# A change to a kernel

A Trainium2 kernel in raw Bass. Each change is traced through the code before it is run; then its result is given, and at the end why.

## The inputs

From the reference program:

~~~python
D_MODEL = 2048
BATCH = 1
SEQ = 256
DEPTH = 2
DEC_BATCH = 8
DEC_SEQ = 4
PAST_LEN = 2048
PAGE_SIZE = 128
N_MIXERS = 2
N_A_LAYERS = (DEPTH + 1) // 2
N_B_LAYERS = DEPTH // 2
A_HEADS = 8
A_DK = D_MODEL // (2 * A_HEADS)
A_DV = D_MODEL // A_HEADS
A_CHUNK = 64
B_EXPAND = 2
B_DINNER = B_EXPAND * D_MODEL
B_HEADDIM = 64
B_HEADS = B_DINNER // B_HEADDIM
B_GROUPS = 8
B_DSTATE = 128
B_DCONV = 4
B_CONV_DIM = B_DINNER + 2 * B_GROUPS * B_DSTATE
B_CHUNK = 128
D_FF = 5632
FFN_CONV = 3
EPS = 1e-6
kernel_name = 'hybrid_mlstm_mamba2_convffn_step'
F32 = jnp.float32
_drawn_inputs = setup_inputs
def setup_inputs(seed: int = 0) -> dict:
    key = jax.random.key(seed)
    ks = iter(jax.random.split(key, 48))
    def nrm(shape, scale):
        return scale * jax.random.normal(next(ks), shape, F32)
    a_cols = 2 * A_HEADS * A_DK + 2 * A_HEADS * A_DV + 2 * A_HEADS
    b_cols = B_DINNER + B_CONV_DIM + B_HEADS
    i_bias = nrm((N_A_LAYERS, A_HEADS), 0.1)
    f_bias = jnp.linspace(3.0, 6.0, A_HEADS, dtype=F32)[None] + nrm((N_A_LAYERS, A_HEADS), 0.1)
    dt0 = jnp.exp(jax.random.uniform(next(ks), (N_B_LAYERS, B_HEADS), F32, math.log(1e-3), math.log(1e-1)))
    b_dt_bias = dt0 + jnp.log(-jnp.expm1(-dt0))
    b_A_log = jnp.log(jax.random.uniform(next(ks), (N_B_LAYERS, B_HEADS), F32, 1.0, 16.0))
    return {
        'x_prompt': nrm((BATCH, SEQ, D_MODEL), 1.0),
        'x_sample': nrm((DEC_BATCH, DEC_SEQ, D_MODEL), 1.0),
        'state_mlstm_C': nrm((N_A_LAYERS, DEC_BATCH, A_HEADS, A_DK, A_DV), 0.3),
        'state_mlstm_n': nrm((N_A_LAYERS, DEC_BATCH, A_HEADS, A_DK), 0.3),
        'state_mlstm_m': nrm((N_A_LAYERS, DEC_BATCH, A_HEADS), 1.0),
        'state_ssm': nrm((N_B_LAYERS, DEC_BATCH, B_HEADS, B_HEADDIM, B_DSTATE), 0.5),
        'state_ssm_conv': nrm((N_B_LAYERS, DEC_BATCH, B_DCONV - 1, B_CONV_DIM), 1.0),
        'state_ffn_conv': nrm((DEPTH, DEC_BATCH, FFN_CONV - 1, 2 * D_FF), 1.0),
        'norm_mix': 1.0 + nrm((DEPTH, D_MODEL), 0.05),
        'norm_ffn': 1.0 + nrm((DEPTH, D_MODEL), 0.05),
        'norm_final': 1.0 + nrm((D_MODEL,), 0.05),
        'a_w_in': nrm((N_A_LAYERS, D_MODEL, a_cols), D_MODEL ** -0.5),
        'a_b_if': jnp.concatenate([i_bias, f_bias], axis=-1),
        'a_w_out': nrm((N_A_LAYERS, A_HEADS * A_DV, D_MODEL), (A_HEADS * A_DV) ** -0.5),
        'b_w_in': nrm((N_B_LAYERS, D_MODEL, b_cols), D_MODEL ** -0.5),
        'b_conv_w': nrm((N_B_LAYERS, B_DCONV, B_CONV_DIM), B_DCONV ** -0.5),
        'b_conv_b': nrm((N_B_LAYERS, B_CONV_DIM), 0.02),
        'b_dt_bias': b_dt_bias,
        'b_A_log': b_A_log,
        'b_D': 1.0 + nrm((N_B_LAYERS, B_HEADS), 0.1),
        'b_norm_w': 1.0 + nrm((N_B_LAYERS, B_DINNER), 0.05),
        'b_w_out': nrm((N_B_LAYERS, B_DINNER, D_MODEL), B_DINNER ** -0.5),
        'f_w_up': nrm((DEPTH, D_MODEL, 2 * D_FF), D_MODEL ** -0.5),
        'f_conv_w': nrm((DEPTH, FFN_CONV, 2 * D_FF), FFN_CONV ** -0.5),
        'f_conv_b': nrm((DEPTH, 2 * D_FF), 0.02),
        'f_w_down': nrm((DEPTH, D_FF, D_MODEL), D_FF ** -0.5),
    }
def setup_inputs(seed=0):
    import zlib
    import numpy as np
    out = dict(_drawn_inputs(seed))
    spreads = {}
    factors = {'f_conv_b': 3.875}
    for name, (base, spread) in spreads.items():
        noise = np.random.default_rng([zlib.crc32(name.encode()), seed]).standard_normal(out[name].shape)
        drawn = base * np.exp(spread * noise) if base else spread * noise
        out[name] = __import__('jax').numpy.asarray(drawn.astype(out[name].dtype))
    for name, factor in factors.items():
        out[name] = (out[name] * factor).astype(out[name].dtype)
    return out
~~~

## The kernel

This version passes the check below. Parts that the changes do not touch are left out, as marked.

~~~python
from contextlib import ExitStack
import numpy as np
import concourse.bass as bass
from concourse import mybir
F32 = mybir.dt.float32
F32R = mybir.dt.float32r
ACT = mybir.ActivationFunctionType
ALU = mybir.AluOpType
P = 128
D_MODEL = 2048
KT = D_MODEL // P
TP, NB, SL = 256, 8, 4
TS = NB * SL
T = TP + TS
A_HEADS, A_DK, A_DV = 8, 128, 256
B_HEADS, B_GROUPS = 64, 8
# ... lines 17 to 58 left out
class Count:
    def __init__(self, base, *terms):
        self.base, self.terms = base, terms
    def plus(self, n):
        return Count(self.base + n, *self.terms)
    def times(self, n):
        return Count(self.base * n, *[(r, s * n) for r, s in self.terms])
    def add(self, reg, step):
        if isinstance(reg, int):
            return Count(self.base + reg * step, *self.terms)
        return Count(self.base, *self.terms, (reg, step))
    def half(self):
        return Count(self.base // 2, *[(r, s // 2) for r, s in self.terms])
    @property
    def value(self):
        v = self.base
        for r, s in self.terms:
            v = r * s + v
        return v
def wait(eng, sem, count):
    if isinstance(count, int):
        count = Count(count)
    if count.base <= 0:
        return
    eng.wait_ge(sem, count.value)
# ... lines 84 to 100 left out
def trunk(nc, d, o):
    with ExitStack() as ctx:
# ... lines 103 to 118 left out
        fold = sb("fold", [P, TS])
# ... lines 120 to 167 left out
        with ExitStack() as st:
            b_out_hi = sb("b_out_hi", [P, KT, T], F32R, st)
            b_out_lo = sb("b_out_lo", [P, KT, T], F32R, st)
            b_io = sb("b_io", [P, 2, 10, T], F32, st)
# ... lines 172 to 180 left out
            b_ys = sb("b_ys", [P, P], F32, st)
            b_amp = sb("b_amp", [64, 1], F32, st)
            b_fade = sb("b_fade", [P, 32, NB], F32, st)
            b_eas = sb("b_eas", [P, 64], F32, st)
# ... lines 185 to 207 left out
        ps = ctx.enter_context(nc.psum_tensor("ps", [P, 8, 512], F32))
        M0, M1, M2, M3 = 4, 5, 6, 7
# ... lines 210 to 244 left out
        b_cbx, b_cbx_out, b_xt_out, b_xs, b_xs_out, b_bmask, b_cbm, b_dlog, b_dexp, b_wts, b_xwr = map(sem, (
            "b_cbx", "b_cbx_out", "b_xt_out", "b_xs", "b_xs_out", "b_bmask", "b_cbm", "b_dlog", "b_dexp",
            "b_wts", "b_xwr"))
        gb_faded, gb_spread, b_cmr, b_yraw, b_ysr, b_gsum = map(sem, (
            "gb_faded", "gb_spread", "b_cmr", "b_yraw", "b_ysr", "b_gsum"))
        b_yst, b_decayed, b_sadd, b_spr, b_yg, b_gsq, b_gms, b_groot, b_gn, b_ghi, b_glo = map(sem, (
# ... lines 251 to 273 left out
        def _(sp):
            def load(c, src, cols):
                wait(sp, w_low, c.plus(-1).times(2))
                sp.dma_start(w_raw[:, c.base % 2, 0:cols], src).then_inc(raw_landed[c.base % 2], 16)
# ... lines 278 to 350 left out
        def _(pe):
            def gemm(c, bank, hi, lo, tiles, first=True, last=True, each=None, at=0, done=True, whole=True):
# ... lines 353 to 355 left out
                for k, t in enumerate(tiles):
# ... lines 357 to 360 left out
                    col = slice((at + k) * P, (at + k + 1) * P)
# ... lines 362 to 369 left out
            def mm(out, lhs, rhs, start=True, stop=True):
                return nc.tensor.matmul(out, lhs, rhs, start=start, stop=stop, skip_group_check=True)
# ... lines 372 to 374 left out
            def norm(k):
                wait(pe, sq_added, KT * (k + 1))
                mm(ps[:, M0, 0:T], mean_mat[:], sumsq[:]).then_inc(mean_ready, 1)
# ... lines 378 to 383 left out
            def turn(out, src):
                return nc.tensor.transpose(out, src, ident[:])
# ... lines 386 to 392 left out
            for t in range(KT):
# ... lines 394 to 396 left out
                col, first, last = slice(t * P, (t + 1) * P), t == 0, t == KT - 1
# ... lines 398 to 422 left out
            def a_mix(u, p, j):
                q, k, v0, v1 = (a_io[:, p, n, :] for n in range(4))
                if j == 0:
# ... lines 426 to 432 left out
                    if u.base > 0:
                        mm(ps[:, M1, 0:T + TS], a_sel[:], a_two[:, 0, :]).then_inc(a_scores, 1)
                    turn_blocks(M2, k)
                    turn_blocks(M3, v0).then_inc(a_kv0, 1)
                    if u.base == 0:
                        pe.wait_ge(ga_done, 1)
                        pe.wait_ge(ga_low, 1)
                        mm(ps[:, M1, 0:T + TS], a_sel[:], a_two[:, 0, :]).then_inc(a_scores, 1)
                if j == 1:
# ... lines 442 to 444 left out
                    mm(ps[:, M3, 0:T], a_sel[:], a_two[:, 1, 0:T]).then_inc(a_v1, 1)
                if j == 2:
# ... lines 447 to 453 left out
                    for e in range(2):
                        ec = slice(e * P, (e + 1) * P)
                        mm(ps[:, M0 + e, 0:TP], a_vt[:, 0, ec], a_prob[:, 0:TP], True, False)
                        mm(ps[:, M0 + e, P:TP], a_vt[:, 1, ec], a_prob[:, TP:TP + P], False, False)
                        mm(ps[:, M0 + e, TP:T], a_vt[:, 2, ec], a_prob[:, TP + P:SC], False, False)
                    wait(pe, a_summed, u.plus(1))
                    mm(ps[:, M2, 0:P], ones[:], a_prob[:, 0:P])
                    mm(ps[:, M2, P:T], ones[:], a_sum[:])
                    wait(pe, a_ysr, u.plus(1))
                    for e in range(2):
                        m = mm(ps[:, M0 + e, TP:T], a_ys[:, e * P:(e + 1) * P], fold[:], False, True)
                    m.then_inc(a_num, 1)
                if j == 3:
                    wait(pe, a_htmp, u.plus(1).times(2))
                    wait(pe, a_vmask, u.plus(1))
                    mm(ps[:, M3, 0:A_DV + 1], a_kw[:, 0, :], a_vt[:, 0, :], True, False)
                    mm(ps[:, M3, 0:A_DV + 1], a_kw[:, 1, :], a_vt[:, 1, :], False, True)
                    mm(ps[:, M3, A_DV + 1:A_DV + 1 + NB], a_kw[:, 2, :], in_batch[:])
                    for n in range(3):
                        mm(ps[:, M0 + n, :], a_k3[:], a_vm[:, 2 * n:2 * n + 2, :]).then_inc(a_cupd, 1)
                if j == 4:
                    wait(pe, a_cadd, u.times(4).plus(1))
                    mm(ps[:, M0, :], a_k3[:], a_vm[:, 6:8, :]).then_inc(a_cupd, 1)
            def a_head(u, p, mixed):
                c = u.times(6)
                for j in range(6):
                    cj = c.plus(C_AIN + j)
                    if mixed is None and j == 3:
                        pe.wait_ge(consts_in, N_CONSTS)
                        gemm(cj, in_bank(cj), hn_hi, hn_lo, range(KT), each=lambda t: norm(0) if t == 2 else None)
                    elif mixed is not None or j > 0:
                        project(cj, c.plus(1 + j - 3) if mixed is not None or j == 5 else Count(0), in_bank(cj))
                    if mixed is not None:
# ... lines 487 to 493 left out
            def out_chunk(c, n0, m, added, hi, lo, tiles, ready=None, ready_at=None):
                for e in range(2):
                    wait(pe, res_added, added.plus(e - 3))
                    gemm(c, (n0 + 2 * m + e) % 4, hi, lo, tiles, at=8 * e, done=e == 1,
                         each=(lambda k: wait(pe, ready, ready_at[k])) if ready is not None and e == 0 else None)
# ... lines 499 to 509 left out
            def ffn(layer, c0, n0, ea0, ed0, k):
# ... lines 511 to 520 left out
                def down_four(h, i, order):
                    for n, (j, q) in enumerate(order):
                        if q == 0:
                            wait(pe, res_added, Count(ed0 + j - 3).add(h, KT).add(i, 4))
                        elif order is FIRST_DOWN and j == 0:
# ... lines 526 to 542 left out
            def gate_columns_b():
                pe.wait_ge(gb_rows, 1)
                for n, row in enumerate((0, 1, 2)):
                    for b in range(3):
                        w = P if b < 2 else TS
                        m = nc.tensor.transpose(ps[0:w, M1 if n < 2 else M2, 192 * (n % 2) + 64 * b:192 * (n % 2) + 64 * b + 64],
                                                b_rows[0:64, row, b * P:b * P + w], ident[0:64, 0:64])
                pe.wait_ge(gb_faded, 1)
                nc.tensor.transpose(ps[:, M2, 192:256], b_xdt[0:64, 0, 0:P], ident[0:64, 0:64])
                pe.wait_ge(gb_spread, 1)
                mm(ps[:, M3, :], mean_mat[0:64, :], b_spread).then_inc(gb_turned, 1)
            def b_mix(u, p, j):
                bT, cT = b_io[:, p, 0, :], b_io[:, p, 1, :]
                if j == 0:
                    wait(pe, b_silu, u.plus(1).times(6))
                    wait(pe, b_groot, u)
                    wait(pe, b_ysr, u.times(4))
                    wait(pe, b_sadd, u.times(8))
                    wait(pe, b_spr, u.times(4))
                    score_blocks(M0, bT, cT)
                    turn_blocks(M1, bT)
                    for k in range(4):
# ... lines 565 to 577 stand in the diff
                    for b in range(NB):
# ... lines 579 to 590 stand in the diff
                    for e, (rows, hc) in enumerate(halves):
# ... lines 592 to 598 stand in the diff
                    wait(pe, b_sadd, u.times(8).plus(2 * k))
                    for half in range(2):
# ... lines 601 to 606 stand in the diff
                    mm(ps[:, M2, 0:T], mean_mat[:], b_io[:, p, 2, :], True, False)
                    wait(pe, b_gsq, u.plus(1).times(4))
                    mm(ps[:, M2, 0:T], mean_mat[:], b_io[:, p, 5, :], False, True).then_inc(b_gms, 1)
            def b_group(u, p, c, mixed, outs=None):
                for j in range(10):
                    if outs is not None:
# ... lines 613 to 616 left out
                        if with_out(p, j):
                            place = OUT_SLOTS[p].index(j)
                            first, second = b_place(u.base - 3 - u.base % 2), b_place(u.base - 2 - u.base % 2)
# ... lines 620 to 628 left out
                    if mixed is not None:
                        if j == 0 and u.base == 1:
# ... lines 631 to 641 left out
            def out_half(c, e, tiles, h, ready=None):
                gemm(c, (N_BIN + 2 * ((c.base - C_BIN) % 2) + e) % 4, *b_out, tiles, h == 0, h == 1, at=8 * e + 4 * h,
# ... lines 644 to 667 left out
            mm(ps[:, M0, 0:T], mean_mat[:], sumsq[:], True, False)
            wait(pe, squared, 5 * KT)
            mm(ps[:, M0, 0:T], mean_mat[:], work[:, 1, :], False, True).then_inc(mean_ready, 1)
        @block.scalar
        def _(act):
# ... lines 673 to 677 left out
            def split_front(c):
                wait(act, raw_landed[c.base % 2], c.half().plus(1).times(16))
                wait(act, front_done, c.plus(-1))
                A(w_hi[:, c.base % 2, 0:FRONT], w_raw[:, c.base % 2, 0:FRONT], ACT.Copy).then_inc(w_high, 1)
            def split_back(c, cols=CH):
                wait(act, chunk_done, c.plus(-1))
                A(w_hi[:, c.base % 2, FRONT:cols], w_raw[:, c.base % 2, FRONT:cols], ACT.Copy).then_inc(w_high, 1)
# ... lines 685 to 687 left out
            def input_high(k, t):
                A(hn_hi[:, t, :], x[:, t, :], ACT.Copy, scale=norm_w[:, k, t:t + 1] if isinstance(t, int)
                  else norm_w[:, k, bass.ds(t, 1)]).then_inc(hn_hi_ready, 1)
            def new_tile(buf, t, added, sq, k):
# ... lines 692 to 694 left out
                if k == 4:
                    at = t.value
                    w = norm_w[:, 4, at:at + 1] if isinstance(at, int) else norm_w[:, 4, bass.ds(at, 1)]
                    A(x[:, at, :], x[:, at, :], ACT.Copy, scale=w).then_inc(y_weighted, 1)
                elif k is not None:
                    input_high(k, t.value)
            def down(c0, tiles_done, sq0, last=False, k=None):
                def pair(i, tail):
                    for j in range(2):
# ... lines 704 to 709 left out
                        if sq0 is not None:
# ... lines 711 to 722 left out
            def gate_part(n):
                cols = slice(n * PART, (n + 1) * PART)
                act.wait_ge(part_in[0][n] if n < 3 else raw_landed[0], 16)
                A(gate_cols(gate_stack(4 * n, 4))[:, :, 0:GATE_COLS], gate_cols(w_raw[:, 0, cols])[:, :, 0:GATE_COLS],
                  ACT.Copy).then_inc(ag_high, 1)
# ... lines 728 to 750 left out
            A(w_hi[:, 0, 0:FRONT], w_raw[:, 0, 0:FRONT], ACT.Copy).then_inc(w_high, 1)
# ... lines 752 to 764 left out
            def gates(j):
                if j == 0:
# ... lines 767 to 770 left out
                    A(a_rows[0:8, 3, :], a_rows[0:8, 2, :], ACT.Exp, scale=-1.0).then_inc(ga_exp, 1)
# ... lines 772 to 774 left out
                if j == 4:
# ... lines 776 to 781 left out
                    A(a_two[0:8, 0, T:T + TS], a_rows[0:8, 8, TP:T], ACT.Copy).then_inc(ga_high, 1)
            def gate_columns():
# ... lines 784 to 788 left out
                A(a_wcol[0:TS, :, 2], cols[0:TS, 1, :, 2], ACT.Copy).then_inc(ga_done, 1)
                act.wait_ge(ga_done, 1)
            def a_post(u, p, j):
                if j >= 4:
                    wait(act, proj_taken, u.times(6).plus(1 + j + 1))
                    A(a_io[:, p, j, :], a_io[:, p, j, :], ACT.Tanh, scale=0.5).then_inc(a_otanh, 1)
            def a_mix(u, p, j):
                h = u.value
                if j == 1:
# ... lines 798 to 809 left out
                    A(a_vt[0:TS, 2, 0:P], ps[0:TS, M3, 2 * P:3 * P], ACT.Copy).then_inc(a_kv0_tok, 1)
                    wait(act, a_dlog, u.plus(1))
                    A(a_dec[:], a_dec[:], ACT.Exp, scale=-1.0).then_inc(a_dexp, 1)
                if j == 2:
# ... lines 814 to 819 left out
                    A(a_em[:], ps[:, M3, 0:T], ACT.Exp, scale=-1.0).then_inc(a_v1_tok, 1)
                if j == 3:
                    for e in range(2):
                        wait(act, a_htmp, u.times(2).plus(e + 1))
                        A(a_out_hi[:, u.times(2).plus(e).value, :], a_h[:, e, :], ACT.Copy).then_inc(a_hhi, 1)
                if j == 4:
# ... lines 826 to 828 left out
                    A(a_cp[:], ps[:, M3, 0:A_DV], ACT.Copy).then_inc(a_cp_ready, 1)
# ... lines 830 to 859 left out
            def ffn(layer, c0, ea0, ed0, k):
                first = 2 * FT * layer
                def half(h):
                    last = layer == 1 and h == 1
                    def pair(i, par, first_pair=False):
                        m = Count(first // 2 + par).add(h, FH).add(i, 2)
                        for j in range(2):
# ... lines 867 to 880 left out
                            A(f_u[:, s, 0:FP - 2], f_pad[:, s, 0:FP - 2], ACT.Identity, bias=w(3),
                              scale=w(0)).then_inc(f_tap0, 1)
                        wait(act, f_prod, m.plus(1))
                        A(act_hi[:, Count(par).add(i, 2).value, :], f_act[:, par, :], ACT.Copy).then_inc(f_ahi, 1)
# ... lines 885 to 897 left out
            def gates_b(j):
                if j == 3:
# ... lines 900 to 903 left out
                    A(b_rows[0:64, 2, :], b_tmp[:, 0, :], ACT.Exp, scale=-1.0).then_inc(gb_exp, 1)
# ... lines 905 to 907 left out
                if j == 6:
                    act.wait_ge(gb_logs, 1)
                    A(b_rows[0:64, 2, :], b_rows[0:64, 2, :], ACT.Exp, scale=-1.0).then_inc(gb_rows, 1)
                    A(b_ea4, b_rows[0:64, 0, TP:T].unsqueeze(1).to_broadcast([64, 4, TS]), ACT.Exp,
                      scale=-1.0).then_inc(gb_faded, 1)
            def gate_columns_b():
                act.wait_ge(gb_turned, 1)
                for n, col in enumerate((b_nac, b_dtc, b_end)):
                    src = ps[:, M1 if n < 2 else M2, 192 * (n % 2):192 * (n % 2) + 192].rearrange(
                        "p (b g h) -> p g b h", b=3, g=B_GROUPS)
                    for b in range(3):
                        w = P if b < 2 else TS
                        A(col[0:w, :, b, :], src[0:w, :, b, :], ACT.Copy, scale=-1.0 if n == 0 else 1.0)
                A(b_eas[:], ps[:, M2, 192:256], ACT.Copy)
                for e in range(2):
                    rows = slice(64 * e, 64 * (e + 1))
                    m = A(b_fade[rows, :, :], ps[rows, M3, :].rearrange("p (m e b) -> p e m b", e=2, b=NB)[:, e, :, :],
                          ACT.Copy, scale=float(D_MODEL))
                m.then_inc(gb_done, 1)
                act.wait_ge(gb_done, 1)
            def b_first_tap(u, p, slot):
# ... lines 929 to 931 left out
                if j < 6:
                    wait(act, b_silu, n)
                    w = lambda tap: b_conv[:, n.value, tap:tap + 1]
                    A(b_u[:, 0:BP - 3], b_pad[:, j % 2, 0:BP - 3], ACT.Identity, bias=w(4), scale=w(0)).then_inc(b_tap0, 1)
                else:
                    wait(act, b_silu, u.times(6).plus(sum(t < 6 for t in B_SLOTS[:slot])))
                    wait(act, b_zready, u.times(4).plus(j - 6))
                    A(b_th[:, 0:T], b_io[:, p, j, :], ACT.Tanh, scale=0.5).then_inc(b_ztanh, 1)
            def b_tanh_of(u, slot):
                j = B_SLOTS[slot]
                if j < 6:
                    wait(act, b_conved, u.times(6).plus(j + 3))
                    wait(act, b_zready, u.times(4).plus(sum(t >= 6 for t in B_SLOTS[:slot])))
                    A(b_th[:, 0:BP - 3], b_u[:, 0:BP - 3], ACT.Tanh).then_inc(b_tanh, 1)
            def samples_high(n):
# ... lines 947 to 952 stand in the diff
                    n = u.times(4).plus(k)
                    wait(act, b_wts, n)
                    wait(act, b_yst, n.times(2))
                    wait(act, b_row_in[k % 2], u.times(2).plus(k // 2 + 1).times(16))
                    for e in range(2):
                        row, col = b_rows[:, 2 * (k % 2) + e, :], lambda b, w: b_nac[0:w, uv, b, 2 * k + e:2 * k + e + 1]
                        A(b_dec[:, e, 0:TP], row[:, 0:TP], ACT.Relu, bias=col(0, P))
                        A(b_dec[:, e, TP:TP + P], row[:, P:TP], ACT.Relu, bias=col(1, P))
                        m = A(b_dec[0:TS, e, TP + P:SC], row[0:TS, TP:T], ACT.Relu, bias=col(2, TS))
                    m.then_inc(b_dlog, 1)
                    wait(act, b_dlog, n.plus(1))
                    A(b_dec[:], b_dec[:], ACT.Exp, scale=-1.0).then_inc(b_dexp, 1)
            def b_mix(u, p, j):
                if j == 1:
                    wait(act, b_cbx, u.plus(1))
                    wait(act, b_yst, u.times(8))
                    wait(act, b_bmask, u)
                    A(b_bt[:, 0:2, :], ps[:, M1, 0:2 * P].rearrange("p (b e) -> p b e", b=2), ACT.Copy)
                    for n in (0, 2):
                        A(b_b3[n * TS:(n + 1) * TS, :], ps[0:TS, M1, 2 * P:3 * P], ACT.Copy)
                    A(b_bt[0:TS, 2, :], ps[0:TS, M1, 2 * P:3 * P], ACT.Copy).then_inc(b_cbx_out, 1)
# ... lines 974 to 991 stand in the diff
                        samples_high(n.plus(1))
                    wait(act, b_yg, n.plus(1))
                    A(b_io[:, p, 2 + k, :], b_io[:, p, 6 + k, :], ACT.Square).then_inc(b_gsq, 1)
            def b_norm_root(u):
                wait(act, b_gms, u.plus(1))
                A(b_r[:], ps[:, M2, 0:T], ACT.Sqrt, bias=eps[:, 0:1]).then_inc(b_groot, 1)
            def b_norm_tiles(u, p, tiles=range(4)):
                for k in tiles:
                    wait(act, b_gn, u.times(4).plus(k + 1))
                    A(b_out_hi[:, b_place(u.base) + k, :], b_io[:, p, 6 + k, :], ACT.Copy).then_inc(b_ghi, 1)
            def b_group(u, p, c, mixed, outs=False):
                for j in range(10):
                    cj = c.plus(in_place(p, j) if outs else j)
                    split_front(cj.plus(2))
                    if mixed is not None:
                        b_decays(mixed, j)
                    if j > 0:
# ... lines 1009 to 1014 stand in the diff
                        split(cj.plus(3))
                    if mixed is not None and j < 9:
                        b_mix(mixed, 1 - p, j + 1)
                    if mixed is None:
# ... lines 1019 to 1021 left out
                if mixed is not None:
                    b_norm_root(mixed)
            b_group(Count(0), 0, Count(C_BIN), None)
            b_group(Count(1), 1, Count(C_BIN + 10), Count(0))
            b_group(Count(2), 0, Count(C_BIN + 20), Count(1))
            b_group(Count(3), 1, Count(C_BIN + 30), Count(2))
            for n in range(4):
                b_group(Count(4 + n), n % 2, Count(C_BIN + 40 + 14 * n), Count(3 + n), outs=True)
# ... lines 1030 to 1035 stand in the diff
                    b_mix(Count(7), 1, j + 1)
            b_norm_root(Count(7))
            b_norm_tiles(Count(7), 1)
            out_part(Count(C_BIN + 104), ED_BIN + 3 * KT, 3 * KT, 3)
            ffn(1, C_F1, EA_F1, ED_F1, 3)
            norm(4)
        @block.vector
        def _(dve):
# ... lines 1044 to 1046 left out
            def low_part(c, cols):
                s = c.base % 2
                TT(w_lo[:, s, cols], w_raw[:, s, cols], w_hi[:, s, cols].bitcast(F32), ALU.subtract).then_inc(w_low, 1)
            def front(c):
                wait(dve, w_high, c.times(2).plus(1))
                low_part(c, slice(0, FRONT))
            def back(c, cols=CH):
                wait(dve, w_high, c.times(2).plus(2))
                low_part(c, slice(FRONT, cols))
# ... lines 1056 to 1058 left out
            def norm(k, between=None):
                if between is not None:
# ... lines 1061 to 1064 left out
            def input_low(k, t):
                wait(dve, hn_hi_ready, t.plus(KT * k + 1))
                t = t.value
                w = norm_w[:, k, t:t + 1] if isinstance(t, int) else norm_w[:, k, bass.ds(t, 1)]
                STT(hn_lo[:, t, :], x[:, t, :], w, hn_hi[:, t, :].bitcast(F32), ALU.mult, ALU.subtract).then_inc(hn_lo_ready, 1)
            def down(c0, n0, last=False, k=None):
                def four(i, tail, order=DOWN):
                    for n, (j, q) in enumerate(order):
# ... lines 1073 to 1079 left out
                        if q == 1 and k is not None:
# ... lines 1081 to 1085 left out
            def out_chunk(c, n0, m, t, k=None, then=None):
# ... lines 1087 to 1091 left out
                if then is not None:
                    then()
                back(c.plus(2))
                for e in range(2):
                    if k is not None:
# ... lines 1097 to 1109 left out
            def gate_part(n):
                cols = slice(n * PART, (n + 1) * PART)
# ... lines 1112 to 1115 left out
            def split_part(n):
                cols = slice(n * PART, (n + 1) * PART)
# ... lines 1118 to 1246 left out
            def a_evict(u):
                wait(dve, a_yraw, u.plus(1))
                V.tensor_copy(a_ys, ps[:, M3, 0:A_DV]).then_inc(a_ysr, 1)
# ... lines 1250 to 1312 left out
            def ffn(layer, c0, n0, ea0, k):
# ... lines 1314 to 1319 left out
                else:
                    dve.wait_ge(b_s_out, 16 * 32)
                    dve.wait_ge(b_sp_out, 16 * 32)
                    dve.wait_ge(b_new_out, 16 * B_GROUPS)
# ... lines 1324 to 1410 left out
            def b_take(u, p, done, bank, slot):
# ... lines 1412 to 1418 left out
                else:
                    TT(b_io[:, p, j, :], src, rstd[:], ALU.mult).then_inc(proj_taken, 1)
            def b_post(u, p, slot):
# ... lines 1422 to 1433 left out
                else:
                    wait(dve, b_ztanh, u.times(4).plus(j - 6 + 1))
                    STT(b_io[:, p, j, :], b_th[:, 0:T], 1.0, b_io[:, p, j, :], ALU.add, ALU.mult).then_inc(b_zready, 1)
            def b_silu_of(u, p, slot):
                j = B_SLOTS[slot]
                n = u.times(6).plus(j)
                if j < 6:
                    wait(dve, b_tanh, n.plus(1))
                    STT(b_io[:, p, j, 0:TP], b_th[:, 0:TP], 1.0, b_u[:, 0:TP], ALU.add, ALU.mult)
                    STT(packed(b_io[:, p, j, :]), b_samples(b_th)[:, :, 0:SL], 1.0, b_samples(b_u)[:, :, 0:SL], ALU.add,
# ... lines 1444 to 1450 left out
            def b_mix(u, p, j):
                uv = u.value
                if j == 1:
                    wait(dve, b_cbx, u.plus(1))
                    wait(dve, b_xwr, u.times(4))
                    wait(dve, b_yst, u.times(8))
                    V.tensor_copy(b_cm[:, :, 0:SL], packed(b_io[:, p, 1, :])).then_inc(b_cmr, 1)
                    TT(heads(b_xdt[:, 0, :]), heads(ps[:, M2, :]), b_dtc[:, uv, 0, :].unsqueeze(2).to_broadcast([P, 8, 64]), ALU.mult)
                    TT(heads(b_xdt[:, 1, :]), heads(ps[:, M3, :]), b_dtc[:, uv, 1, :].unsqueeze(2).to_broadcast([P, 8, 64]),
                       ALU.mult).then_inc(b_xt_out, 1)
# ... lines 1461 to 1464 left out
                if j == 2:
                    wait(dve, b_xs, u.plus(1))
                    TT(heads(b_xdt[0:TS, 2, :]), heads(ps[0:TS, M2, :]),
                       b_dtc[0:TS, uv, 2, :].unsqueeze(2).to_broadcast([TS, 8, 64]), ALU.mult).then_inc(b_xs_out, 1)
# ... lines 1469 to 1471 left out
            def b_weights(u, j):
                if j in (2, 4, 6, 8):
# ... lines 1474 to 1477 left out
                    TT(b_dec[:], b_dec[:], b_cb[:].unsqueeze(1).to_broadcast([P, 2, SC]), ALU.mult).then_inc(b_wts, 1)
                    if j == 2:
                        samples_low(n)
            def b_outputs(u, p, j):
# ... lines 1482 to 1493 stand in the diff
                        TT(s, s, ps[:, M0 + half, :].rearrange("p (b n) -> p b n", b=4), ALU.add).then_inc(b_sadd, 1)
                    if k < 3:
                        samples_low(n.plus(1))
            def b_norm_root(u):
                wait(dve, b_groot, u.plus(1))
                b_link(u, 5, V.reciprocal(b_r[:], b_r[:]))
            def b_norm_scale(u, p, tiles=range(4)):
                for k in tiles:
                    tile = b_io[:, p, 6 + k, :]
                    STT(tile, tile, b_normw[:, u.times(4).plus(k).value, 0:1], b_r[:], ALU.mult, ALU.mult).then_inc(b_gn, 1)
            def b_norm_low(u, p, tiles=range(4)):
                for k in tiles:
                    wait(dve, b_ghi, u.times(4).plus(k + 1))
                    t = b_place(u.base) + k
                    TT(b_out_lo[:, t, :], b_io[:, p, 6 + k, :], b_out_hi[:, t, :].bitcast(F32),
                       ALU.subtract).then_inc(b_glo, 1)
            def b_group(u, p, c, mixed, outs=None):
                for j in range(10):
                    mixes, even = mixed is not None and j < 9, j % 2 == 1
                    cj = c.plus(j if outs is None else in_place(p, j))
                    normed = NORM_SLOTS.get(j, ()) if u.base > 1 else ()
# ... lines 1515 to 1519 left out
                    b_take(u, p, cj.plus(1), (N_BIN + 10 * p + j) % 4 if outs is None else 2 + j % 2, j)
                    out = outs is not None and with_out(p, j)
# ... lines 1522 to 1537 left out
                    if mixed is None:
                        gates_b(j)
                if mixed is None:
# ... lines 1541 to 1569 left out
            for first, last in Y_PARTS:
                t = slice(first, last)
# ... lines 1572 to 1575 left out
        def _(pool):
# ... lines 1577 to 1579 left out
            def until(sem, count):
                wait(pool, sem, count)
                if isinstance(count, Count) and count.terms:
                    pool.sem_inc(pool_passed, 1)
            def add_square(r, square):
                until(squared, r.plus(1))
                until(sq_added, r)
                G.tensor_tensor(sumsq[:], sumsq[:], square, ALU.add).then_inc(sq_added, 1)
            def residual(norms, sq0, used=None, layer=None, tiles=KT):
                until(mean_ready, norms)
                if used is not None:
                    until(*used)
                if layer is not None:
# ... lines 1593 to 1600 left out
            def mixed_out(layer):
                if layer == 0:
# ... lines 1603 to 1606 left out
                    until(a_hlo, Count(2 * A_HEADS))
                else:
                    pool.wait_ge(b_s_out, 16 * 32)
                    pool.wait_ge(b_sp_out, 16 * 32)
                    pool.wait_ge(b_new_out, 16 * B_GROUPS)
# ... lines 1612 to 1614 left out
            own.link(G.tensor_tensor(fold[:], ident[:, 0:TS], ident[:, TS:2 * TS], ALU.add))
            own.link(G.tensor_tensor(fold[:], fold[:], ident[:, 2 * TS:3 * TS], ALU.add))
            G.tensor_tensor(fold[:], fold[:], ident[:, 3 * TS:P], ALU.add)
            own.link(G.tensor_tensor(a_pick[:], ident[:, 0:8], ident[:, TS:TS + 8], ALU.add))
            pool.wait_ge(mid_in, N_MID)
            def a_mix(u, p, j):
                if j == 0:
                    until(a_v1, u)
                    G.tensor_copy(a_sel[:], a_pick[:, bass.ds(u.value, 1)].to_broadcast([P, P])).then_inc(a_sel_ready, 1)
                if j == 1 and not (u.base == A_HEADS - 1 and not u.terms):
                    nxt = u.plus(1)
                    until(a_c_out[1 - p], nxt.half().times(16))
                    pool.dma_start(a_c[:, 1 - p, :, :], d["a_c"][nxt.value]).then_inc(a_c_in[1 - p], 16)
                if j == 2:
                    until(a_v1_tok, u.plus(1))
                    until(a_cupd, u.times(4))
                    until(a_klow, u.plus(1))
                    G.tensor_tensor(a_vm[:], a_v3[:].bitcast(F32).unsqueeze(1).to_broadcast([3 * TS, NB, A_DV]),
                                    in_batch[0:3 * TS, :].unsqueeze(2).to_broadcast([3 * TS, NB, A_DV]), ALU.mult).then_inc(a_vmask, 1)
                if j == 5:
                    until(a_cadd, u.plus(1).times(4))
                    pool.dma_start(o["C_s"][u.value], a_c[:, p, :, :]).then_inc(a_c_out[p], 16)
                    until(a_cp_ready, u.plus(1))
                    pool.dma_start(o["C_p"][u.value], a_cp[:]).then_inc(a_cp_out, 16)
            def head(u, p):
                for j in range(6):
                    a_mix(u, p, j)
            head(Count(0), 0)
            with pool.Fori(0, 3) as i:
                for n in range(2):
                    head(Count(1 + n, (i, 2)), 1 - n)
            head(Count(7), 1)
# ... lines 1647 to 1649 left out
            def ffn(layer, k):
                first = 2 * FT * layer
                pool.wait_ge(f_old_in, 16 * (layer + 1))
                def half(h):
                    with pool.Fori(0, FH // 2) as i:
                        for s in range(4):
                            n = Count(s).add(h, 2 * FH).add(i, 4)
                            until(f_conved, n.plus(first + 1 + 4 * layer))
                            pad = f_samples(f_pad[:, s, :])
                            G.tensor_copy(pad[:, :, 0:2], f_old[:, n.value, :].rearrange("p (b k) -> p b k", k=2)).then_inc(f_prefix, 1)
                            until(f_tap0, n.plus(first + 1))
# ... lines 1661 to 1670 left out
            until(mean_ready, 3)
            def load_state(n):
                pool.dma_start(b_sT[:], d["b_sT"][n.value]).then_inc(b_sT_in, 16)
            def b_fill(u, j):
                n = u.times(6).plus(j)
                if j == 0:
                    until(b_old_in, u.plus(1).times(16))
                until(b_conved, n.plus(1))
                G.tensor_copy(b_samples(b_pad[:, j % 2, :])[:, :, 0:3],
                              b_old[:, j, :].rearrange("p (b k) -> p b k", k=3)).then_inc(b_prefix, 1)
            def b_post(u, p, j):
# ... lines 1682 to 1685 left out
                if j == 0:
                    until(b_new_out, u.times(16))
                until(b_tap0, n.plus(1))
                G.tensor_copy(b_new[:, j, 0:3], b_pad[:, j % 2, TP:TP + 3])
                G.tensor_copy(b_new[:, j, 3:].rearrange("p (b k) -> p b k", k=3), pad[:, :, SL:SL + 3]).then_inc(b_kept, 1)
                if j == 5:
                    until(b_prefix, n.plus(1))
                    if u.base < B_GROUPS - 1:
                        pool.dma_start(b_old[:], d["b_old"][u.plus(1).value]).then_inc(b_old_in, 16)
                    until(b_kept, n.plus(1))
                    pool.dma_start(o["bconv"][u.value], b_new[:]).then_inc(b_new_out, 16)
            def b_first(u, j):
                if j in (1, 2, 4, 6):
                    k = j // 2
                    n, uv, ch = u.times(4).plus(k), u.value, slice(k * P, (k + 1) * P)
                    until(b_xs_out, u.plus(1))
                    until(b_yst, n.times(2))
# ... lines 1703 to 1705 left out
                                            b_xdt[0:w, b, ch].rearrange("p (h e) -> p h e", e=64),
                                            b_end[0:w, uv, b, 2 * k:2 * k + 2].unsqueeze(2).to_broadcast([w, 2, 64]), ALU.mult)
                    m.then_inc(b_xwr, 1)
                if j in (1, 3, 5, 7):
                    k = (j - 1) // 2
# ... lines 1711 to 1719 stand in the diff
                    until(b_dlog, n.plus(-1))
                    first = n.times(2).value
                    pair = slice(first, first + 2) if isinstance(first, int) else bass.ds(first, 2)
                    pool.dma_start(b_rows[:, 2 * (k % 2):2 * (k % 2) + 2, :],
                                   decays[pair, :].unsqueeze(0).to_broadcast([P, 2, T])).then_inc(b_row_in[k % 2], 16)
                if j == 0:
                    load_rows(0)
                if j == 1:
                    until(b_cbx_out, u.plus(1))
                    until(b_blow, u.plus(1))
                    G.tensor_tensor(b_bm[:], b_b3[:].bitcast(F32).unsqueeze(1).to_broadcast([3 * TS, NB, P]),
                                    in_batch[0:3 * TS, :].unsqueeze(2).to_broadcast([3 * TS, NB, P]), ALU.mult).then_inc(b_bmask, 1)
                if j in (2, 4, 6, 8):
                    k = (j - 2) // 2
# ... lines 1734 to 1739 stand in the diff
                if j in (3, 5, 7, 9):
                    k = (j - 3) // 2
                    n = u.times(4).plus(k)
                    until(b_sadd, n.plus(1).times(2))
                    pool.dma_start(o["ssm_s"][n.value], b_s[:]).then_inc(b_s_out, 16)
                    if k in (1, 2):
                        until(b_gsq, n.plus(1))
                        until(b_gsum, u.times(2).plus(k - 1))
                        G.tensor_tensor(b_io[:, p, 2, :], b_io[:, p, 2, :], b_io[:, p, 2 + k, :], ALU.add).then_inc(b_gsum, 1)
                    until(b_spr, n.plus(1))
                    pool.dma_start(o["ssm_p"][n.value], b_sp[:]).then_inc(b_sp_out, 16)
            def b_group(u, p, mixed):
                if mixed is not None:
                    b_mix(mixed, 1 - p, 0)
                for j in range(10):
                    if mixed is not None:
# ... lines 1756 to 1759 left out
                    if j == 9 and u.base < B_GROUPS - 1:
                        b_fill(u.plus(1), 0)
                    if mixed is not None and j < 9:
                        b_mix(mixed, 1 - p, j + 1)
            pool.dma_start(b_old[:], d["b_old"][0]).then_inc(b_old_in, 16)
            load_state(Count(0))
# ... lines 1766 to 1780 left out
            residual(3, Count(3 * KT), (b_glo, Count(4 * B_GROUPS)), 1)
            ffn(1, 3)
            pool.wait_ge(f_new_out, 32)
def kernel(**inputs):
# ... lines 1785 to 1807 left out
    def by_group(*parts):
        return np.concatenate([v.reshape(v.shape[:-1] + (B_GROUPS, -1)) for v in parts], axis=-1).reshape(parts[0].shape[:-1] + (-1,))
# ... lines 1810 to 1888 left out
~~~

## The check

Each version is built for the chip and then run in the instruction-level simulator with its race detector on. The run must end, and the outputs must be finite and agree with the reference within bounds. A version can fail by a data race, a semaphore race, a deadlock, NaN or inf, wrong values, a read of memory that it has not written, or a refusal by the build. The simulator fills memory that was never written with NaN and refuses most reads of bytes that still belong to an earlier tile. The race detector takes semaphore waits and drains, with what follows from them, as order. Queue order serves between TensorE's matmuls and transposes, except in the row-tile case below; on another engine it does not order a compute instruction's write after an earlier compute instruction's read, whatever the distance. It also counts as data races, when nothing orders them, two engines on one PSUM bank and 32-partition quadrant, reads included; two matmuls from different row tiles of one tiling mode into one bank and quadrant; and two Pool instructions in which different Q7 cores both read or both write the same 16 partitions, the cores being counted from each operand's start partition. A wait on an engine's compute instruction covers its earlier compute instructions. Most reads of SBUF or PSUM bytes last written under another tensor's name are refused, padding included.

## Change 1, to the kernel above

~~~diff
--- before.py
+++ after.py
@@ -565,13 +565,17 @@
                         turn(ps[:, M2, k * P:(k + 1) * P], b_io[:, p, 2 + k, 0:P])
                         m = turn(ps[:, M3, k * P:(k + 1) * P], b_io[:, p, 2 + k, P:TP])
                     m.then_inc(b_cbx, 1)
-                if j in (1, 3, 5, 7):
-                    k = (j - 1) // 2
-                    if j == 1:
-                        wait(pe, b_xt_out, u.plus(1))
-                        for n in range(4):
-                            m = turn(ps[0:TS, M2, n * P:(n + 1) * P], b_io[:, p, 2 + n, TP:T])
-                        m.then_inc(b_xs, 1)
+                if j == 1:
+                    wait(pe, b_xt_out, u.plus(1))
+                    for n in range(4):
+                        m = turn(ps[0:TS, M2, n * P:(n + 1) * P], b_io[:, p, 2 + n, TP:T])
+                    m.then_inc(b_xs, 1)
+                if j in (2, 4, 6, 8):
+                    k = (j - 2) // 2
+                    wait(pe, b_wts, u.times(4).plus(k + 1))
+                    wait(pe, b_xs_out, u.plus(1))
+                    wait(pe, b_yg, u.times(4).plus(k))
+                    wait(pe, b_ysr, u.times(4).plus(k))
                     wait(pe, b_cmr, u.plus(1))
                     wait(pe, b_spr, u.times(4).plus(k))
                     wait(pe, b_sT_in, u.times(4).plus(k + 1).times(16))
@@ -579,12 +583,6 @@
                         g = b % 4
                         m = mm(ps[TS * g:TS * (g + 1), M3, P:2 * P], b_cm_of[b], b_sT[:, b, :], b < 4, b >= 4)
                     m.then_inc(b_yraw, 1)
-                if j in (2, 4, 6, 8):
-                    k = (j - 2) // 2
-                    wait(pe, b_wts, u.times(4).plus(k + 1))
-                    wait(pe, b_xs_out, u.plus(1))
-                    wait(pe, b_yg, u.times(4).plus(k))
-                    wait(pe, b_ysr, u.times(4).plus(k + 1))
                     halves = [(slice(64 * e, 64 * (e + 1)), slice(k * P + 64 * e, k * P + 64 * (e + 1))) for e in range(2)]
                     for e, (rows, hc) in enumerate(halves):
                         mm(ps[rows, M2, 0:TP], b_xdt[:, 0, hc], b_dec[:, e, 0:TP], True, False)
@@ -592,7 +590,6 @@
                         mm(ps[rows, M2, P:TP], b_xdt[:, 1, hc], b_dec[:, e, TP:TP + P], False, False)
                     for e, (rows, hc) in enumerate(halves):
                         mm(ps[rows, M2, TP:T], b_xdt[:, 2, hc], b_dec[:, e, TP + P:SC], False, False)
-                    mm(ps[:, M2, TP:T], b_ys[:], fold[:], False, True).then_inc(b_yst, 1)
                     wait(pe, b_xlow, u.times(4).plus(k + 1))
                     wait(pe, b_bmask, u.plus(1))
                     wait(pe, b_spr, u.times(4).plus(k))
@@ -601,6 +598,8 @@
                         mm(ps[:, M0 + half, :], b_x3[:], b_bm[:, 4 * half:4 * half + 4, :])
                     mm(ps[:, M3, 0:P], b_xw[:, 0, :], b_bt[:, 0, :], True, False)
                     mm(ps[:, M3, 0:P], b_xw[:, 1, :], b_bt[:, 1, :], False, True).then_inc(b_yst, 1)
+                    wait(pe, b_ysr, u.times(4).plus(k + 1))
+                    mm(ps[:, M2, TP:T], b_ys[:], fold[:], False, True).then_inc(b_yst, 1)
                 if j == 9:
                     wait(pe, b_gsum, u.plus(1).times(2))
                     wait(pe, b_yg, u.plus(1).times(4))
@@ -947,6 +946,16 @@
                 wait(act, b_xwr, n.plus(1))
                 A(b_x3[0:TS, :], b_xw[0:TS, 2, :], ACT.Copy)
                 A(b_x3[TS:2 * TS, :], b_xw[0:TS, 2, :], ACT.Copy).then_inc(b_xhigh, 1)
+            def b_carried(u, j):
+                if j in (2, 4, 6, 8):
+                    k = (j - 2) // 2
+                    n = u.times(4).plus(k)
+                    wait(act, b_yraw, n.plus(1))
+                    for e in range(2):
+                        head = n.times(2).plus(e).value
+                        col = slice(head, head + 1) if isinstance(head, int) else bass.ds(head, 1)
+                        m = A(b_ys[:, 64 * e:64 * (e + 1)], ps[:, M3, P + 64 * e:P + 64 * (e + 1)], ACT.Copy, scale=b_eas[:, col])
+                    m.then_inc(b_ysr, 1)
             def b_decays(u, j):
                 if j in (1, 3, 5, 7):
                     uv, k = u.value, (j - 1) // 2
@@ -974,18 +983,12 @@
                 if j in (2, 4, 6, 8):
                     k = (j - 2) // 2
                     n = u.times(4).plus(k)
-                    wait(act, b_yraw, n.plus(1))
-                    for e in range(2):
-                        head = n.times(2).plus(e).value
-                        col = slice(head, head + 1) if isinstance(head, int) else bass.ds(head, 1)
-                        m = A(b_ys[:, 64 * e:64 * (e + 1)], ps[:, M3, P + 64 * e:P + 64 * (e + 1)], ACT.Copy, scale=b_eas[:, col])
-                    m.then_inc(b_ysr, 1)
                     if k == 0:
                         samples_high(n)
                 if j in (3, 5, 7, 9):
                     k = (j - 3) // 2
                     n = u.times(4).plus(k)
-                    wait(act, b_yst, n.times(2).plus(2))
+                    wait(act, b_yst, n.times(2).plus(1))
                     wait(act, b_sp_out, n.times(16))
                     A(b_sp[:], ps[:, M3, 0:P], ACT.Copy).then_inc(b_spr, 1)
                     if k < 3:
@@ -1009,6 +1012,8 @@
                         b_tanh_of(u, j - 1)
                     if u.base > 1:
                         b_norm_tiles(u.plus(-2), p, NORM_SLOTS.get(j, ()))
+                    if mixed is not None:
+                        b_carried(mixed, j)
                     split_back(cj.plus(2))
                     b_first_tap(u, p, j)
                     if outs and with_out(p, j):
@@ -1030,6 +1035,7 @@
             b_norm_tiles(Count(6), 0)
             for j in range(10):
                 b_decays(Count(7), j)
+                b_carried(Count(7), j)
                 if j < C_PART:
                     split(Count(C_BIN + 96 + j + 2))
                 if j < 9:
@@ -1482,12 +1488,11 @@
                 if j in (3, 5, 7, 9):
                     k = (j - 3) // 2
                     n = u.times(4).plus(k)
-                    wait(dve, b_yst, n.times(2).plus(1))
+                    wait(dve, b_yst, n.times(2).plus(2))
                     y = b_io[:, p, 2 + k, :]
                     b_link(u, k + 1, STT(y, b_io[:, p, 2 + k, :], b_skip[:, n.value, 0:1], ps[:, M2, 0:T], ALU.mult, ALU.add))
                     wait(dve, b_zready, n.plus(1))
                     TT(b_io[:, p, 6 + k, :], y, b_io[:, p, 6 + k, :], ALU.mult).then_inc(b_yg, 1)
-                    wait(dve, b_yst, n.times(2).plus(2))
                     wait(dve, b_decayed, n.plus(1))
                     for half in range(2):
                         s = b_s[:, 4 * half:4 * half + 4, :]
@@ -1711,9 +1716,6 @@
                     n = u.times(4).plus(k)
                     until(b_s_out, n.times(16))
                     pool.dma_start(b_s[:], d["b_s"][n.value]).then_inc(b_s_in, 16)
-                    if not (u.base == B_GROUPS - 1 and k == 3):
-                        until(b_yraw, n.plus(1))
-                        load_state(n.plus(1))
             def b_mix(u, p, j):
                 def load_rows(k):
                     n = u.times(4).plus(k)
@@ -1734,6 +1736,9 @@
                     n = u.times(4).plus(k)
                     if k < 3:
                         load_rows(k + 1)
+                    if not (u.base == B_GROUPS - 1 and k == 3):
+                        until(b_yraw, n.plus(1))
+                        load_state(n.plus(1))
                     until(b_s_in, n.plus(1).times(16))
                     dec = b_fade[:, n.value, :].unsqueeze(2).to_broadcast([P, NB, P])
                     G.tensor_tensor(b_s[:], b_s[:], dec, ALU.mult).then_inc(b_decayed, 1)
~~~

### Trace

1. The diff, hunk by hunk.
 - PE `b_mix`: the four x transposes stay at j == 1. The carried-state product (bank M3, columns P:2P, `b_yraw`) moves from j in (1, 3, 5, 7) to j in (2, 4, 6, 8), after waits on `b_wts`, `b_xs_out`, `b_yg` and `b_ysr` >= 4u+k.
 - PE, next hunk: the old wait on `b_ysr` >= 4u+k+1, which stood before the M2 products, goes.
 - PE: the fold product (M2, columns TP:T, from `b_ys`) moves behind the M3 state product, with the wait `b_ysr` >= 4u+k+1 directly before it. The two increments of `b_yst` swap meaning.
 - ACT: new `b_carried` holds the scaled copy from M3 to `b_ys`. It leaves `b_mix` and is called in the group loop and in the tail loop. The `b_sp` copy waits for `b_yst` >= 2n+1.
 - DVE: `b_outputs` waits once, for `b_yst` >= 2n+2.
 - Pool: `load_state(n+1)` moves from `b_first` to `b_mix` at j in (2, 4, 6, 8), before the decay of `b_s`.

2. Counts of `b_yst`. With n = 4u+k, the M3 state product now gives 2n+1 and the fold gives 2n+2. For n = 0 these are 1 and 2, for n = 5 they are 11 and 12, for n = 31 they are 63 and 64. ACT reads `ps[:, M3, 0:P]` after 2n+1, which is the state product. DVE reads M2 after 2n+2, which is the fold, and that also covers the earlier M0 and M1 products. Both increments come from one engine in issue order. The waits on `n.times(2)` and `u.times(8)` still mean complete units. This closes.

3. Does the fold still accumulate properly? The products `mm(ps[rows, M2, 0:TP], ..., True, False)` clear the bits of the bank on each 64-row half. The TP:T product then overwrites and sets bits, and the fold with start False adds. The matmuls moved in between go to M0, M1 and M3, and a clear reaches only its own bank, as the PSUM page of the Trainium skill states. The sums hold.

4. Is `b_ys` safe against the next write? `b_carried` for n+1 waits for `b_yraw` >= n+2. That product is issued after the fold of n on PE, and a wait on an engine's compute instruction covers its earlier compute instructions. The read of `b_ys` by the fold therefore precedes the rewrite. The fold itself waits for `b_ysr` >= n+1. This closes.

5. Can the new Pool wait form a cycle? For k = 0, Pool in `b_mix` j = 2 does `load_rows(1)` and then `until(b_yraw, n+1)`. PE needs `b_wts` >= n+1, which comes from rows that `load_rows(0)` fetched at j = 0, `b_xs_out` from DVE, and `b_sT_in` >= 16(n+1), issued a unit earlier (for n = 0 by `load_state(Count(0))`). No printed wait among these needs Pool's later work. PE's later wait `b_xlow` >= n+1 needs `b_xwr`, which `b_first` makes for k = 0 at j = 1. For k = 1, `b_first` at j = 2 waits for `b_yst` >= 2n with n = 4u+1, the fold of k = 0. That fold waits for `b_ysr`, made by ACT `b_carried` at j = 2. Some of the call sites in Pool's and PE's loops are left out, but the printed lines show no cycle. In the tail, `b_carried(Count(7), j)` follows `b_decays` and precedes `b_mix(..., j + 1)`, so the `b_sp` wait for 2n+1 still follows the copy that it depends on nothing from.

6. `load_state(n+1)` overwrites `b_sT` after `b_yraw` >= n+1, the last read of `b_sT` for unit n. The next `b_sT_in` wait is for 16(n+2). The exception for u = 7, k = 3 is kept. This closes.

7. Now bank M3 around the new order. The writer of the carried product is `m = mm(ps[TS * g:TS * (g + 1), M3, P:2 * P], ...)` with `m.then_inc(b_yraw, 1)`. The reader is ACT: `wait(act, b_yraw, n.plus(1))`, then two copies from `ps[:, M3, P + 64 * e:P + 64 * (e + 1)]`, ending in `b_ysr`. After `b_yraw`, PE goes on to the M2 products, then M0 and M1, then `mm(ps[:, M3, 0:P], b_xw[:, 0, :], b_bt[:, 0, :], True, False)` and its second half. The wait `b_ysr` >= 4u+k+1 stands only after these. Does anything hold the M3 write until ACT has finished reading M3?

8. The waits between, for u = 0, k = 0:
 - `b_xlow` >= 1. `samples_low` is fed by `samples_high(0)`, which ACT runs in `b_mix` j = 2, called at the end of loop trip j = 1 (`b_mix(mixed, 1 - p, j + 1)`). `b_carried(mixed, 2)` runs later, in trip 2. So this count does not cover the copy.
 - `b_bmask` >= 1, from Pool after `b_cbx_out` and `b_blow`, early in the unit.
 - `b_spr` >= 0 and `b_sadd` >= 0, which pass at once.
 For k = 1 the same holds. `b_xlow` >= 2 comes from `samples_high(n.plus(1))` in ACT `b_mix` j = 3, at the end of trip 2, before `b_carried` at j = 4. `b_spr` >= 1 and `b_sadd` >= 2 belong to unit 0. For k = 3, n = 31, `b_xlow` >= 32, `b_spr` >= 31 and `b_sadd` >= 62 all precede the copy of n = 31.

9. So PE's write to M3 columns 0:P and ACT's read of M3 columns P:2P are both released by the same `b_yraw` and nothing orders one against the other. The columns are disjoint, but both accesses take all 128 partitions of bank M3. The Trainium skill's page "PSUM — Partial Sum Buffer" states that two engines collide on one bank and quadrant even at different addresses, and the check counts it as a race. Before the change, `wait(pe, b_ysr, u.times(4).plus(k + 1))` stood ahead of the M2 products and so also ahead of the M3 product. That wait was the order, and it has moved behind the write.

10. Does the new early wait `b_ysr` >= 4u+k help? It covers the copy of the previous unit only, which the fold of that unit already waited for. It does not cover the copy of n. The other neighbours on M3 are in order: the carried product waits for `b_spr` >= n before it overwrites M3 after ACT's `b_sp` read, and the `b_sp` read waits for the state product. On M2, DVE's read follows the fold and `b_yg` holds the next product.

11. Weighing. Accumulation, counts, `b_ys`, `b_sT` and the Pool order close, and the printed lines show no deadlock. The first fault met is in the first mixed unit: ACT's read of M3 in `b_carried` against PE's state product into M3, unordered in all 32 units whatever the timing. The values themselves would be finite and right in the simulator, as the columns are disjoint, so the race report is the way it fails.

Verdict before the run: it fails with a data race (chance of passing: 4 in 100).

### Result

The version failed with a data race.

~~~text
PsumBankConflict: PSUM bank conflict (core 0): Activation READ(ps) and the earlier PE WRITE(ps) both use PSUM bank 7, partitions 0-31, and nothing orders them: the earlier instruction is PE instruction #10487 and engine Activation is only synchronized with PE instructions through #10477.
Prior Instruction I-5662 :  PE Matmult out=[dt.float32@ps_set+3584:[[4096, 128], [1, 128]]] in=[dt.float32@b_bt_set+128:[[384, 128], [1, 128]], dt.float32@b_xw_set+128:[[384, 128], [1, 128]]] start_tensor_calc=False stop_tensor_calc=True tile_size=(128, 128) tile_position=(0, 0)  update:S[b_yst]++1
Current Instruction I-15261 : ACT Activation wait:S[b_yraw]>=1 out=[dt.float32@b_ys_set:[[128, 128], [1, 64]]] in=[dt.float32@ps_set+3712:[[4096, 128], [1, 64]], 0, dt.float32@b_eas_set:[[64, 128], [1, 1]], 0] func=ActivationFunctionType.Copy 
~~~

## Trying a fix

Step 9 already found this. PE #10487 is the second matmul into ps[:, M3, 0:P] with b_xw and b_bt; its update makes b_yst 1. The ACT copy into b_ys waits only for b_yraw >= 1, hence PE #10477. The moved b_ysr wait must stand before the M3 pair.

~~~diff
--- before.py
+++ after.py
@@ -597,7 +597,7 @@
                     for half in range(2):
                         mm(ps[:, M0 + half, :], b_x3[:], b_bm[:, 4 * half:4 * half + 4, :])
+                    wait(pe, b_ysr, u.times(4).plus(k + 1))
                     mm(ps[:, M3, 0:P], b_xw[:, 0, :], b_bt[:, 0, :], True, False)
                     mm(ps[:, M3, 0:P], b_xw[:, 1, :], b_bt[:, 1, :], False, True).then_inc(b_yst, 1)
-                    wait(pe, b_ysr, u.times(4).plus(k + 1))
                     mm(ps[:, M2, TP:T], b_ys[:], fold[:], False, True).then_inc(b_yst, 1)
                 if j == 9:
~~~

For unit n, b_ysr >= n+1 follows both ACT reads of M3, so the state pair cannot meet them, and the later fold is still covered. No count changes. The copy needs b_yraw, not b_yst 2n+1, so PE and ACT form no new cycle. The M2, M0 and M1 products stay ahead of the wait. What remains is a hidden deadlock from Pool's moved b_yraw wait, whose surrounding loops are partly left out; the printed lines make it unlikely. Chance of passing: 83 in 100.

The patched version passed the check.

The run confirms the forecast: with the `b_ysr` wait ahead of the M3 pair the check passes, and no deadlock shows from Pool's moved `b_yraw` wait, which the forecast had judged beside left-out loops. It was not run on a chip. The patch cures the fault; it gives up only the overlap of that pair with the `b_ys` copy. The M2, M0 and M1 products may still run beside the copy, and the rest of the change stays. No printed line shows another place to mend.

## Why change 1 failed

The rule comes from the message and the check: two engines on one PSUM bank and quadrant must be ordered, whatever the columns.

A chip is exposed too: the Trainium skill's PSUM page reports collisions at disjoint columns, with an error and mostly wrong data for the reader. Whether the accesses would overlap in time there is not run.

The trace in hindsight. The right cause was reached, decided by steps 7 to 9.

Step 9 is false where it says "both released by the same `b_yraw`": of these two accesses only ACT's read waits on it; PE's write follows its own increment in program order, behind waits on `b_xlow`, `b_bmask`, `b_spr` and `b_sadd`.

Step 8 rests partly on `samples_low`, whose body is left out; the message settles it for n = 0, since it reports that nothing orders ACT's copy and the PE write. Step 5 rests on left-out call sites; the patched version keeps that Pool order and ran to its end. Step 11's "finite and right" is a guess, not run.

To carry over. When a wait is moved behind later matmuls, list every write it used to hold back, not just the one it visibly feeds, and compare those writes with the guarded read by PSUM bank and quadrant rather than by column.
